# A change to a kernel

A Trainium2 kernel in raw Bass. Each change is traced through the code before it is run; then its result is given, and at the end why.

## The inputs

From the reference program:

~~~python
D_MODEL = 1024
BATCH = 1
SEQ = 1024
DEPTH = 1
DEC_BATCH = 8
DEC_SEQ = 8
PAST_LEN = 2048
PAGE_SIZE = 128
HEAD_DIM = 64
N_RWKV_HEADS = 8
RWKV_WIDTH = N_RWKV_HEADS * HEAD_DIM
N_Q_HEADS = 8
N_KV_HEADS = 2
GROUP = N_Q_HEADS // N_KV_HEADS
ATT_WIDTH = N_Q_HEADS * HEAD_DIM
KV_WIDTH = N_KV_HEADS * HEAD_DIM
MIX_WIDTH = RWKV_WIDTH + ATT_WIDTH
DECAY_LORA = 64
AAA_LORA = 64
GATE_LORA = 128
RWKV_COLS = 3 * RWKV_WIDTH + DECAY_LORA + AAA_LORA + GATE_LORA
IN_COLS = RWKV_COLS + ATT_WIDTH + 2 * KV_WIDTH
RWKV_SPLITS = (RWKV_WIDTH, 2 * RWKV_WIDTH, 3 * RWKV_WIDTH,
               3 * RWKV_WIDTH + DECAY_LORA, 3 * RWKV_WIDTH + DECAY_LORA + AAA_LORA)
WINDOW = 128
ROPE_THETA = 500000.0
ROPE_DIM = HEAD_DIM // 4
D_FF = 2816
N_ADA = 9
NORM_EPS = 1e-5
LNX_EPS = 64e-5
NEG_INF = -1e30
kernel_name = 'hymba_rwkv7_swa_sink_macaron_adaln_step'
~~~

The reference program's inputs, by name, type and shape:

~~~text
x_prompt: float32 [1, 1024, 1024]
x_sample: float32 [8, 8, 1024]
c_prompt: float32 [1, 1024]
c_sample: float32 [8, 1024]
state_wkv: float32 [1, 8, 8, 64, 64]
state_shift: float32 [1, 8, 1792]
cache_k: float32 [1, 8, 128, 2, 64]
cache_v: float32 [1, 8, 128, 2, 64]
w_ada: float32 [1, 1024, 9216]
b_ada: float32 [1, 9216]
norm_ffn1: float32 [1, 1024]
ffn1_w_gu: float32 [1, 1024, 5632]
ffn1_w_down: float32 [1, 2816, 1024]
norm_mix: float32 [1, 1024]
w_in: float32 [1, 1024, 2560]
mu_shift: float32 [1, 1792]
rwkv_w0: float32 [1, 512]
rwkv_w2: float32 [1, 64, 512]
rwkv_a0: float32 [1, 512]
rwkv_a2: float32 [1, 64, 512]
rwkv_g2: float32 [1, 128, 512]
rwkv_k_k: float32 [1, 512]
rwkv_k_a: float32 [1, 512]
rwkv_r_k: float32 [1, 8, 64]
ln_x_w: float32 [1, 512]
ln_x_b: float32 [1, 512]
attn_sinks: float32 [1, 8]
w_out: float32 [1, 1024, 1024]
norm_ffn2: float32 [1, 1024]
ffn2_w_gu: float32 [1, 1024, 5632]
ffn2_w_down: float32 [1, 2816, 1024]
norm_final: float32 [1024]
~~~

## The kernel

This version passes the check below. Parts that the changes do not touch are left out, as marked.

~~~python
from contextlib import ExitStack
import numpy as np
import concourse.bass as bass
from concourse import mybir
F32 = mybir.dt.float32
F32R = mybir.dt.float32r
ALU = mybir.AluOpType
ACT = mybir.ActivationFunctionType
AX = mybir.AxisListType
P = 128
D = 1024
KD = D // P
NP_TOK = 1024
NSEQ = 8
TSEQ = 8
NS_TOK = NSEQ * TSEQ
T = NP_TOK + NS_TOK
D_FF = 2816
N_ADA = 9
HD = 64
RW = 512
PAIRS = RW // P
U_COLS = 1792
UC = U_COLS // P
WINDOW = 128
EPS = 1e-5
LNX_EPS = 64e-5
# ... lines 28 to 34 stand in the diff
         ("rwkv_r_k", PAIRS), ("ln_x_w", PAIRS), ("ln_x_b", PAIRS)]
def row_starts(rows):
    at, out = 0, {}
# ... lines 38 to 44 left out
KB = 1024
# ... lines 46 to 50 left out
WT_AT = HL_AT + KD * TB
# ... lines 52 to 60 left out
def make_constants():
    p = np.arange(P)
    blk = (p[:, None] // HD) == (p[None, :] // HD)
    lo, lc = p % HD, np.arange(HD)
    out = {
# ... lines 66 to 68 left out
        "spread": (p[:, None, None] == 32 * np.arange(4)[None, :, None]).repeat(P, axis=2).reshape(P, 4 * P),
        "head_sum": blk * 1.0,
        "head_mean": blk / HD,
    }
    same = (lo[:, None] // TSEQ) == (lc[None, :] // TSEQ)
# ... lines 74 to 88 stand in the diff
    out["mask_p"] = np.where(ok, 0.0, -1e30)
    t, k = p[:, None] % TSEQ, np.arange(WINDOW + TSEQ)[None, :]
    row = 2 * np.arange(PAIRS)[:, None] + (p // HD)[None, :]
    out["to_rows"] = (row[:, :, None] == np.arange(8)).transpose(1, 0, 2).reshape(P, 8 * PAIRS)
# ... lines 93 to 119 left out
class Core:
    def __init__(self, nc, dram, ctx):
        self.nc, self.dram, self.ctx = nc, dram, ctx
        self.phase_sems = []
        self.psum = [ctx.enter_context(nc.psum_tensor(f"bank{i}", [P, 512], F32)) for i in range(8)]
# ... lines 125 to 157 left out
    def at(self, name, off, shape, dt=F32):
        assert off % 4 == 0 and off + 4 * int(np.prod(shape[1:])) <= END, name
        return self.nc.alloc_sbuf_tensor_at(name, shape, dt, offset=off)
    def c(self, name):
        a, n = CONST_COL[name]
        return self.const[:, a:a + n]
    def sem(self, name):
        sem = self.nc.alloc_semaphore(name)
        self.phase_sems.append(sem)
        return sem
# ... lines 168 to 175 left out
    def mod(self, i, k, s0=0, n=1):
# ... lines 177 to 181 left out
class Ada:
    def __init__(self, k, name, buffers, bank):
        self.k, self.bank = k, k.psum[bank]
        self.buffers = [k.at(f"{name}{j}", at, [P, 2, D]) for j, at in enumerate(buffers)]
        self.loaded = [k.sem(f"{name}_loaded{j}") for j in range(len(buffers))]
        self.used, self.rows, self.turned, self.added = (k.sem(f"{name}_{n}") for n in ("used", "rows", "turned", "added"))
        self.sems = (*self.loaded, self.used, self.rows, self.turned, self.added)
# ... lines 189 to 200 left out
    def turn(self, pe, n, out):
# ... lines 202 to 204 left out
        ins.then_inc(self.turned, 1)
    def copy(self, dve, n):
        dve.wait_ge(self.used, 4 * n + 4)
        dve.tensor_copy(self.k.mod_rows[:], self.bank[:, 0:256]).then_inc(self.rows, 1)
    def add(self, dve, n, i, out):
        k = self.k
        at = slice(KD * i, KD * i + KD) if isinstance(i, int) else bass.ds(KD * i, KD)
        dve.wait_ge(self.turned, n + 1)
        dve.tensor_tensor(k.mods[:, at, :].rearrange("p (j h) s -> p j h s", h=2),
                          out.rearrange("p (h j s) -> p j h s", h=2, j=4)[:, :, :, 0:9],
                          k.par1[:, at].rearrange("p (j h) -> p j h", h=2).unsqueeze(3).broadcast_to([P, 4, 2, 9]),
                          ALU.add).then_inc(self.added, 1)
        dve.drain()
def finish_mods(dve, k, i):
# ... lines 219 to 224 left out
    dve.drain()
class Norm:
    def __init__(self, k, name, i_shift, bank, sq_at, t_at, root_at):
        self.k, self.i_shift = k, i_shift
        self.bank = k.psum[bank:bank + NT]
# ... lines 230 to 233 left out
        (self.sq_done, self.sq_used, self.root_done, self.inv_done, self.spread_mm, self.t_done, self.hi_done,
         self.lo_even, self.lo_odd, self.samples_done) = (
            k.sem(f"{name}_{n}") for n in ("sq_done", "sq_used", "root_done", "inv_done", "spread_mm", "t_done",
# ... lines 237 to 240 left out
    def squares(self, act, t, j, after=None):
# ... lines 242 to 272 left out
    def step(self, dve, t, c):
# ... lines 274 to 276 left out
        if v >= 4:
            if c % 2:
                dve.wait_ge(self.lo_odd, (v - 3) // 2)
            else:
                dve.drain()
# ... lines 282 to 369 left out
        ins = pe.matmul(out, wl, rh, start=False, stop=(n == last))
# ... lines 371 to 379 left out
    ins = dve.scalar_tensor_tensor(x[:, a:a + np_], bank[:, 0:np_], gate[:, 0:1], x[:, a:a + np_], ALU.mult, ALU.add)
    if np_ < n:
        ins = dve.tensor_tensor(per_seq(scratch), per_seq(bank[:, np_:n]), over_tokens(gate[:, 1:9]), ALU.mult)
# ... lines 383 to 385 left out
class Inputs:
    NX = NP_TOK // P + 1
    def __init__(self, k, norm, ada):
        self.k, self.norm, self.ada, self.turned = k, norm, ada, k.psum[7][:, 256:512]
# ... lines 390 to 422 left out
        for names, tile, at in ((ROWS1, self.rows1, AT1), (ROWS2, self.rows2, AT2)):
# ... lines 424 to 429 left out
    def pe(self, pe):
        k, norm, ada, ident = self.k, self.norm, self.ada, self.k.c("ident")
# ... lines 432 to 532 left out
        self.hi, self.lo = [t[:, 0] for t in halves], [t[:, 1] for t in halves]
# ... lines 534 to 538 left out
        at = bass.ds(f, 1)
# ... lines 540 to 553 left out
        self.weight_in, self.x_final, self.turned, self.squared, self.root_done, self.inv_done, self.half_done, self.half_scaled, self.act_scaled, self.rows_done, self.y_out = (
            k.sem(f"y_{n}") for n in ("weight_in", "x_final", "turned", "squared", "root_done", "inv_done", "half_done", "half_scaled", "act_scaled", "rows_done", "y_out"))
# ... lines 556 to 654 left out
def ffn(k, name, w_gu, w_down, i_shift):
# ... lines 656 to 698 left out
    with nc.Block() as block:
        @block.sync
        def _(sp):
# ... lines 702 to 766 left out
        def _(pool):
# ... lines 768 to 807 left out
        def _(pe):
# ... lines 809 to 900 left out
            def last_group():
# ... lines 902 to 933 left out
                for n, out in enumerate((k.psum[0], k.psum[3])):
                    hi, lo = win.split_of(n)
# ... lines 936 to 952 left out
        def _(act):
# ... lines 954 to 1001 left out
        def _(dve):
# ... lines 1003 to 1149 left out
class InWeights:
    def __init__(self, k):
# ... lines 1152 to 1158 left out
        lo = [k.at(f"w_in_lo{j}", at, [P, KD, P], F32R) for j, at in enumerate((GATE_AT + 4 * KB, GATE_AT + 12 * KB, WT_AT + 44 * KB))]
        self.hi, self.lo = hi, lo
# ... lines 1161 to 1167 left out
        f, sem = WIN_ORDER[n], self.loaded[n % 2]
# ... lines 1169 to 1176 left out
    def low(self, pool, n):
        hi, lo = self.split_of(n)
# ... lines 1179 to 1184 left out
GATE_AT = R2_AT + TB + 4 * RW + 4 * PAIRS * P
# ... lines 1186 to 1197 left out
        ins = pe.matmul(bank[32 * t:32 * t + 8, 0:n], k.c("to_rows")[:, 8 * m:8 * m + 8], sq[:, a:a + n],
                        start=(m == 0), stop=(m == PAIRS - 1))
# ... lines 1200 to 1205 left out
        ins = row_to_heads(k, pe, banks[t], m, t, rows)
    return ins
def rwkv_keys(k, win, u_last, max_done, ss_done, t_done, o_done, kk_ready, last_done):
# ... lines 1209 to 1211 left out
    k.bon = k.at("bon", R1_AT, [P, PAIRS, T])
# ... lines 1213 to 1215 left out
    turned = k.psum[5][:, 0:256]
# ... lines 1217 to 1426 left out
def input_projection(k):
# ... lines 1428 to 1464 left out
    def at(n, t):
        return 2 * t + n + 1 if n < 2 else NT * n + t + 1
# ... lines 1467 to 1485 left out
    with k.nc.Block() as block:
        @block.sync
        def _(sp):
# ... lines 1489 to 1548 left out
        def _(pool):
# ... lines 1550 to 1562 left out
        def _(pe):
# ... lines 1564 to 1695 left out
        def _(act):
            def evac(n, t):
# ... lines 1698 to 1700 left out
                if f >= UC:
# ... lines 1702 to 1704 left out
                    else:
                        act.copy(dst, src[:, 0:width]).then_inc(q_free, 1)
# ... lines 1707 to 1724 left out
            def values_and_sinks():
                for g in range(2):
                    act.wait_ge(v_mm, g + 1)
                    act.copy(v_tok[:, 4 * g:4 * g + 4].rearrange("p b n -> p (b n)"), bank_t[g][:]).then_inc(v_done, 1)
                for g in range(2):
                    act.wait_ge(old_mm, g + 1)
                    act.copy(k_old[:, 4 * g:4 * g + 4].rearrange("p b n -> p (b n)"), bank_s[g][:]).then_inc(old_done, 1)
# ... lines 1732 to 1737 left out
                act.copy(k.k_rows[:], bank_o[:, 0:P]).then_inc(rows_done, 1)
# ... lines 1739 to 1751 left out
            def copy_turned(u):
# ... lines 1753 to 1756 left out
                for w in windows(b):
                    r = slice(0, TSEQ if b is None and w else P)
                    act.copy(probT[r, w].rearrange("p h n -> p (h n)"), bank_t[w][r, :]).then_inc(t_done, 1)
# ... lines 1760 to 1794 left out
            def copy_last(act):
                act.wait_ge(last_mm, 1)
                act.copy(k.last_rows[0:9 * UC, :], bank_t[1][0:9 * UC, 0:P]).then_inc(last_done, 1)
# ... lines 1798 to 1812 left out
        def _(dve):
# ... lines 1814 to 1817 left out
            def add_previous(n, t):
# ... lines 1819 to 1829 left out
                if t == 2:
# ... lines 1831 to 1833 left out
                    dve.scalar_tensor_tensor(z[:, NP_TOK:T:TSEQ], k.prev[:, f:NR:UC], mu, z[:, NP_TOK:T:TSEQ],
                                             ALU.mult, ALU.add).then_inc(z_done, 1)
# ... lines 1836 to 1841 left out
            def rope(c):
# ... lines 1843 to 1847 left out
                dve.drain()
                dve.tensor_tensor(k.qkv[:, c], k.qkv[:, c], rot[c % 2][:], ALU.add).then_inc(roped, 1)
            def masked(u):
# ... lines 1851 to 1861 left out
                dve.drain()
                dve.tensor_tensor(k.es[j], sink, k.mx[j], ALU.subtract)
                dve.tensor_scalar(k.neg_mx[j], k.mx[j], -1.0, None, ALU.mult).then_inc(max_done, 1)
            def normalised(u):
# ... lines 1866 to 1868 left out
                dve.drain()
                dve.reciprocal(k.sums[j], k.sums[j])
                dve.drain()
# ... lines 1872 to 1882 left out
            dve.drain().then_inc(prev_done, 1)
            for n in range(NC):
# ... lines 1885 to 1895 left out
                            dve.reciprocal(k.kk_rows[0:72, :], k.kk_rows[0:72, :]).then_inc(kk_ready, 1)
                if n + 2 < NC:
                    head(n + 2)
# ... lines 1899 to 1908 stand in the diff
HALVES = (slice(0, HD), slice(HD, P))
NCHUNK = NP_TOK // HD
def count(steps, done, name):
    return len(steps) * done + steps.index(name) + 1
class ChunkSet:
    def __init__(self, k, n, at):
        self.mb = k.at(f"mb{n}", at, [P, 2, PAIRS, HD])
        self.mk = k.at(f"mk{n}", at + 2 * KB, [P, 2, PAIRS, HD])
        self.vk_tok = k.at(f"vk_tok{n}", at + 4 * KB, [P, 2, PAIRS, HD])
        self.b_tok = k.at(f"b_tok{n}", at + 6 * KB, [P, PAIRS, HD])
        self.tt = k.at(f"tt{n}", at + 7 * KB, [P, PAIRS, HD])
        self.v_tok, self.k_tok = self.vk_tok[:, 0], self.vk_tok[:, 1]
# ... lines 1921 to 1931 stand in the diff
        return self.bank[1 - LOCAL_LEVELS.index(m) % 2]
def half(bank, n):
    return bank[:, 256 * n:256 * n + 256].rearrange("p (m j) -> p m j", m=PAIRS)
def by_kind(bank):
    return bank[:].rearrange("p (g m j) -> p g m j", g=2, m=PAIRS)
def heads_mm(pe, out, lhs, rhs, start=True, stop=True):
# ... lines 1938 to 1943 stand in the diff
        for r, other in zip(HALVES, reversed(HALVES)):
            ins = pe.matmul(out[other, m], lhs[r, m], rhs[r, m], start=(m == 0), stop=stop and m == PAIRS - 1)
    ins.then_inc(done, 1)
def heads_both(pe, straight, cross):
    (out, lhs, rhs, start, stop), (out_x, lhs_x, rhs_x, stop_x, done_x) = straight, cross
    for m in range(PAIRS):
        for r in HALVES:
            ins = pe.matmul(out[r, m], lhs[r, m], rhs[r, m], start=start and m == 0, stop=stop and m == PAIRS - 1)
        for r, other in zip(HALVES, reversed(HALVES)):
            ins_x = pe.matmul(out_x[other, m], lhs_x[r, m], rhs_x[r, m], start=(m == 0), stop=stop_x and m == PAIRS - 1)
    if done_x is not None:
        ins_x.then_inc(done_x, 1)
    return ins
# ... lines 1957 to 1960 left out
SAMPLE_CHUNK = NCHUNK
SAMPLE_LEVELS = (2, 4)
def rwkv_heads(k):
# ... lines 1964 to 1966 left out
    sets = [ChunkSet(k, n, R2_AT + 8 * KB * n) for n in range(3)] + [ChunkSet(k, 3, region_b)]
    streams = [Local(k, s, R2_AT + 24 * KB + 2 * KB * s) for s in range(2)]
    state, w_new, u_new = (k.at(n, slots[12] + KB * j, [P, PAIRS, HD]) for j, n in enumerate(("state", "w_new", "u_new")))
# ... lines 1970 to 1981 left out
    NI = NCHUNK // 2
    NE = NP_TOK // HD
    seq_pe, seq_act, state_done, state_zero = (k.sem(n) for n in ("seq_pe_steps", "seq_act_steps", "state_done", "state_zero"))
    w_begun, o_begun, s_begun = (k.sem(f"seq_{n}") for n in ("w_begun", "o_begun", "s_begun"))
    wkv_turned, wkv_rows, bonus_full = k.sem("wkv_turned"), k.sem("wkv_rows"), k.sem("bonus_full")
    (s_rows_in, s_turned, s_state_in, pad_done, decays_done, ends_done, kseq_done, bseq_done, s_w, s_w_new, s_u, s_u_new, s_o,
     s_o_done, s_back, s_back_done) = (
        k.sem(f"smp_{n}") for n in ("rows_in", "turned", "state_in", "pad_done", "decays_done", "ends_done", "kseq_done",
                                    "bseq_done", "w", "w_new", "u", "u_new", "o", "o_done", "back", "back_done"))
    (n_mean, n_dev, n_sq, n_sum, n_var, n_root, n_inv, n_back, n_scaled, n_bonus, n_out, n_hi, n_lo) = (
        k.sem(f"gns_{n}") for n in ("mean", "dev", "sq", "sum", "var", "root", "inv", "back", "scaled", "bonus", "out", "hi", "lo"))
# ... lines 1993 to 1998 left out
    w_ps, u_ps, o_ps, s_ps = (half(b, 0) for b in (bank_w, bank_u, bank_o, bank_s))
# ... lines 2000 to 2004 left out
    def a_of(c):
        return chunk(k.aa, 0, c)
    def b_of(c):
        return chunk(k.bb, 0, c)
    def r_of(c):
        return chunk(k.u, 0, c)
# ... lines 2011 to 2014 left out
    def last_step(c):
        return f"tt{SAMPLE_LEVELS[-1]}" if c == SAMPLE_CHUNK else LOCAL_LAST
# ... lines 2017 to 2022 left out
    def tokens(tensor, i):
        m, a, n, _ = unit(i)
        return tensor[:, m, a:a + n]
    def sample(tensor):
        return tensor[:, 0:PAIRS, NP_TOK:T]
    def work_bank(i):
        return k.psum[2 + i % 2]
    def gate_bank(i):
# ... lines 2031 to 2041 stand in the diff
            for src, dst in ((4, k_end), (None, b_end)):
                x = sample(k.bb) if src is None else k.u[:, src:src + PAIRS, NP_TOK:T]
# ... lines 2044 to 2057 stand in the diff
                if c % 2 and 0 <= m < PAIRS:
                    pool.wait_ge(state_done, 2 * m + 1)
                    pool.tensor_tensor(k.bon[:, m], k.bon[:, m], k.u[:, 8 + m], ALU.mult).then_inc(bonus_full, 1)
            first_inverse(streams[0], SAMPLE_CHUNK)
            pool.wait_ge(streams[0].pe, count(LOCAL_PE, NI, "tok"))
            pool.memset(a_pad[:], 0.0)
            pool.drain()
            for s in range(NSEQ):
                at = slice(NP_TOK + TSEQ * s, NP_TOK + TSEQ * s + TSEQ)
                ins = pool.tensor_copy(a_pad[:, :, s, TSEQ * s:TSEQ * s + TSEQ], k.aa[:, :, at])
            ins.then_inc(pad_done, 1)
            for m in range(PAIRS):
                ins = pool.tensor_tensor(decays[:, m], k.c("ident_folded").unsqueeze(1).broadcast_to([P, NSEQ, HD]),
                                         k.p_end[:, m, NE:].unsqueeze(2).broadcast_to([P, NSEQ, HD]), ALU.mult)
            ins.then_inc(decays_done, 1)
            def low_part(c):
                pool.wait_ge(att_hi, c + 1)
                if c == 2:
                    pool.wait_ge(seq_pe, count(SEQ_PE, NCHUNK - 1, "s"))
                pool.tensor_tensor(k.hl[:, 4 + c], k.qkv[:, c], k.hh[:, 4 + c].bitcast(F32), ALU.subtract).then_inc(att_lo, 1)
            def bonus(i):
                pool.wait_ge(f_scaled, i + 1)
                pool.tensor_tensor(tokens(k.u, i), tokens(k.u, i), tokens(k.bon, i), ALU.add).then_inc(f_bonus, 1)
# ... lines 2081 to 2086 left out
            pool.tensor_tensor(wo.lo[0][:], wo.first[:], wo.hi[0][:].bitcast(F32), ALU.subtract).then_inc(wo.lo_done, 1)
            pool.wait_ge(bias_done, PAIRS)
            for i in range(FSAMPLE):
# ... lines 2090 to 2092 left out
                if i == 9:
                    pool.wait_ge(n_scaled, 1)
                    pool.tensor_tensor(sample(k.u), sample(k.u), sample(k.bon), ALU.add).then_inc(n_bonus, 1)
            for i in range(FSAMPLE - 3, FSAMPLE):
                low(i)
                if i == FSAMPLE - 2:
                    pool.wait_ge(n_hi, 1)
                    pool.tensor_tensor(sample(k.hl), sample(k.u), sample(k.hh).bitcast(F32), ALU.subtract).then_inc(n_lo, 1)
        @block.tensor
        def _(pe):
            ident = k.c("ident")
            eye = k.c("ident_folded").unsqueeze(1).broadcast_to([P, PAIRS, HD])
# ... lines 2105 to 2111 stand in the diff
                if c == SAMPLE_CHUNK:
                    heads_mm(pe, out_b, b, ar).then_inc(st.pe, 1)
                    heads_mm(pe, out_k, kk, ar).then_inc(st.pe, 1)
                    return
                heads_both(pe, (out_b, b, ar, True, True), (out_k, kk, ar, True, st.pe)).then_inc(st.pe, 1)
            def turns(st, c):
                n = c // 2
                if c == SAMPLE_CHUNK:
                    pe.wait_ge(ends_done, 1)
                    pe.wait_ge(st.dve, count(LOCAL_DVE, n, "mask_b"))
                    heads_mm(pe, half(st.bank[0], 0), a_of(c), b_of(c))
                    heads_mm(pe, half(st.bank[0], 1), b_end, eye).then_inc(st.pe, 1)
                    pe.wait_ge(st.dve, count(LOCAL_DVE, n, "mask_k"))
                    heads_mm(pe, half(st.bank[1], 0), v_of(c), eye)
                    heads_mm(pe, half(st.bank[1], 1), k_end, eye).then_inc(st.pe, 1)
                    return
                pe.wait_ge(st.dve, count(LOCAL_DVE, n, "mask_k"))
                heads_both(pe, (half(st.bank[0], 0), a_of(c), b_of(c), True, True), (half(st.bank[1], 0), v_of(c), eye, True, None))
                heads_both(pe, (half(st.bank[0], 1), b_of(c), eye, True, True), (half(st.bank[1], 1), k_of(c), eye, True, st.pe)).then_inc(st.pe, 1)
            def value_w(c):
                return w_ps, sets[c % 4].mk[:, 0], sets[c % 4].v_tok, False, w_begun
            def value_o(c):
                return o_ps, sets[c % 4].v_tok, sets[c % 4].mk[:, 1], False, o_begun
            def value_s(c):
                return s_ps, sets[c % 4].k_tok, sets[c % 4].v_tok, False, s_begun
# ... lines 2137 to 2185 stand in the diff
                pe.wait_ge(s_begun, c + 1)
                heads_mm(pe, o_ps, u_new[:], cs.mb[:, 1], False, True).then_inc(seq_pe, 1)
                heads_mm(pe, s_ps, cs.b_tok[:], u_new[:], False, True).then_inc(seq_pe, 1)
            def state_in(m):
                if m == 0:
                    pe.wait_ge(s_rows_in, 16 * 2 * PAIRS)
                    pe.wait_ge(streams[0].dve, count(LOCAL_DVE, NI, last_step(SAMPLE_CHUNK)))
# ... lines 2193 to 2199 left out
            def sample_w():
                cs = sets[0]
                pe.wait_ge(s_state_in, PAIRS)
                pe.wait_ge(pad_done, 1)
                pe.wait_ge(seq_act, count(SEQ_ACT, NCHUNK - 1, "o"))
# ... lines 2205 to 2208 left out
            def sample_o_start():
                cs = sets[0]
                heads_mm(pe, o_ps, cs.v_tok, cs.mk[:, 1], True, False)
                for s in range(NSEQ):
                    at = slice(TSEQ * s, TSEQ * s + TSEQ)
# ... lines 2214 to 2219 stand in the diff
                heads_mm(pe, o_ps, u_new[:], sets[0].mb[:, 1], False, True).then_inc(s_o, 1)
            def sample_state(m):
                cs, out = sets[0], k.psum[m % 2]
# ... lines 2223 to 2234 left out
                    for r in HALVES:
                        ins = pe.matmul(out[r, HD * s:HD * s + HD], s_state[r, m, s], decays[r, m, s], start=False,
                                        stop=(s == NSEQ - 1))
# ... lines 2238 to 2244 stand in the diff
                pe.wait_ge(seq_act, count(SEQ_ACT, (a + n) // HD - 1, "o"))
                pe.matmul(work_bank(i)[:, 0:n], k.c("head_mean"), tokens(k.u, i), start=True, stop=True).then_inc(f_mean, 1)
            def sums(i):
                pe.wait_ge(f_sq, i + 1)
                if i == 0:
                    pe.wait_ge(state_done, NCHUNK)
# ... lines 2251 to 2264 left out
            def gate(i):
# ... lines 2266 to 2269 left out
                m, a, n, _ = unit(i)
                pe.matmul(gate_bank(i)[:, 0:n], g2[:, P * m:P * m + P], k.u[:, 13, a:a + n], start=True, stop=True
                          ).then_inc(f_gate, 1)
            def sample_mean():
                pe.wait_ge(s_o_done, 1)
                pe.matmul(half(bank_smp, 0), k.c("head_mean"), sample(k.u), start=True, stop=True).then_inc(n_mean, 1)
# ... lines 2276 to 2281 left out
            def sample_back():
                pe.wait_ge(n_inv, 1)
                for m in range(PAIRS):
                    pe.matmul(half(bank_smp, 1)[:, m], k.c("from_rows")[SROWS, P * m:P * m + P], rows[SROWS, 0:HD],
                              start=True, stop=True)
                for m in range(PAIRS):
                    ins = pe.matmul(half(bank_smp, 0)[:, m], g2[:, P * m:P * m + P], k.u[:, 13, NP_TOK:T], start=True, stop=True)
# ... lines 2289 to 2361 stand in the diff
            tt_step(st, c, 4)
            seq_so(NCHUNK - 1)
            mean(6)
# ... lines 2365 to 2395 left out
            for m in range(PAIRS):
                ins = pe.transpose(k.psum[1][0:HD, P * m:P * m + P], state[:, m], ident)
            ins.then_inc(wkv_turned, 1)
        @block.vector
        def _(dve):
# ... lines 2401 to 2408 stand in the diff
                dve.tensor_tensor(cs.mb[:], by_kind(st.bank[0]), causal(c), ALU.mult).then_inc(st.dve, 1)
# ... lines 2410 to 2431 stand in the diff
                dve.drain()
                dve.tensor_tensor(state[:], state[:], k.p_end[:, :, c:c + 1].broadcast_to([P, PAIRS, HD]), ALU.mult
                                  ).then_inc(state_done, 1)
# ... lines 2435 to 2449 left out
            def scaled(i):
                dve.wait_ge(f_back, i + 1)
                m, a, n, _ = unit(i)
# ... lines 2453 to 2464 left out
            def sample_norm(step):
                o = sample(k.u)
                if step == "dev":
                    dve.wait_ge(n_mean, 1)
                    dve.tensor_tensor(o, o, half(bank_smp, 0), ALU.subtract).then_inc(n_dev, 1)
# ... lines 2470 to 2476 left out
                elif step == "scaled":
                    dve.wait_ge(n_back, 1)
                    dve.tensor_tensor(o, o, half(bank_smp, 1), ALU.mult)
                    dve.drain()
                    dve.tensor_tensor(o, o, per_pair("ln_x_w"), ALU.mult).then_inc(n_scaled, 1)
                else:
                    dve.wait_ge(n_bonus, 1)
                    dve.tensor_tensor(o, o, half(bank_smp, 0), ALU.mult).then_inc(n_out, 1)
            dve.wait_ge(state_zero, 1)
            for i in range(NI):
                c0, c1 = 2 * i, 2 * i + 1
                s0, s1 = streams
                masks(s0, c0)
                masks(s1, c1)
                level1(s0, c0)
                level1(s1, c1)
# ... lines 2493 to 2505 stand in the diff
            masks(st, c)
            deviation(0)
            deviation(1)
            level1(st, c)
            x_step(st, c, 2)
# ... lines 2511 to 2523 left out
            dve.wait_ge(streams[0].tok, NI + 1)
# ... lines 2525 to 2540 left out
            gated(FSAMPLE - 2)
            gated(FSAMPLE - 1)
        @block.scalar
# ... lines 2544 to 2550 stand in the diff
            def seq_u(c):
                act.wait_ge(seq_pe, count(SEQ_PE, c, "u"))
                act.copy(u_new[:], u_ps).then_inc(seq_act, 1)
            def seq_o(c):
                act.wait_ge(seq_pe, count(SEQ_PE, c, "o"))
                act.copy(r_of(c), o_ps).then_inc(seq_act, 1)
# ... lines 2557 to 2565 left out
            def high(i):
                act.wait_ge(f_out, i + 1)
                act.copy(tokens(k.hh, i), tokens(k.u, i)).then_inc(f_hi, 1)
            def state_in(m):
                act.wait_ge(s_turned, m + 1)
                act.copy(four_banks(s_state, m), k.psum[m % 2][:]).then_inc(s_state_in, 1)
            def state_out(m):
                act.wait_ge(s_back, m + 1)
                act.copy(four_banks(out_rows, m), k.psum[m % 2][:]).then_inc(s_back_done, 1)
            def high_part(c):
                act.copy(k.hh[:, 4 + c], k.qkv[:, c]).then_inc(att_hi, 1)
            for i in range(NI):
                c0, c1 = 2 * i, 2 * i + 1
                s0, s1 = streams
                if i:
                    seq_w(c0 - 2)
                tok(s0, c0)
                if i:
                    seq_u(c0 - 2)
                tok(s1, c1)
                if i:
# ... lines 2587 to 2592 stand in the diff
                    act.wait_ge(bonus_full, m + 1)
                    act.activation(k.bon[:, m], k.bon[:, m], ACT.Identity, bias=k.p2("ln_x_b", m), scale=1.0).then_inc(bias_done, 1)
            seq_w(NCHUNK - 2)
            square(0)
            square(1)
            tok(streams[0], SAMPLE_CHUNK)
            seq_u(NCHUNK - 2)
            square(2)
            square(3)
            seq_o(NCHUNK - 2)
            high_part(0)
# ... lines 2604 to 2609 stand in the diff
            high_part(3)
            state_in(0)
            state_in(1)
# ... lines 2613 to 2618 left out
            act.copy(w_new[:], w_ps).then_inc(s_w_new, 1)
# ... lines 2620 to 2622 left out
            act.copy(u_new[:], half(bank_w, 1)).then_inc(s_u_new, 1)
            act.wait_ge(s_o, 1)
            act.copy(r_of(SAMPLE_CHUNK), o_ps).then_inc(s_o_done, 1)
# ... lines 2626 to 2628 left out
            act.copy(wo.hi[0][:], wo.first[:]).then_inc(wo.hi_done, 1)
# ... lines 2630 to 2641 left out
            act.copy(sample(k.hh), sample(k.u)).then_inc(n_hi, 1)
# ... lines 2643 to 2645 left out
            act.copy(wkv_rows_t[:].rearrange("p g j -> p (g j)"), k.psum[1][0:HD, :]).then_inc(wkv_rows, 1)
        @block.sync
        def _(sp):
            state_v = d["state_wkv"][0].rearrange("s (m h) i j -> m h i s j", h=2)
            out_v = d["sample_wkv"][0].rearrange("s (m h) i j -> m h i s j", h=2)
            for m in range(PAIRS):
# ... lines 2652 to 2658 stand in the diff
            sp.wait_ge(att_lo, PAIRS)
            sp.dma_start(k.x[:, 0:4], d["x_spill"][:, 0:4]).then_inc(k.x_back, 16)
            for m in range(PAIRS):
                sp.wait_ge(s_back_done, m + 1)
                for h, r in enumerate(HALVES):
# ... lines 2664 to 2689 left out
    for name, shape in OUTS:
# ... lines 2691 to 2695 left out
~~~

## The check

Each version is built for the chip and then run in the instruction-level simulator with its race detector on. The run must end, and the outputs must be finite and agree with the reference within bounds. A version can fail by a data race, a semaphore race, a deadlock, NaN or inf, wrong values, a read of memory that it has not written, or a refusal by the build. The simulator fills memory that was never written with NaN and refuses most reads of bytes that still belong to an earlier tile. The race detector takes semaphore waits and drains, with what follows from them, as order. Queue order serves between TensorE's matmuls and transposes, except in the row-tile case below; on another engine it does not order a compute instruction's write after an earlier compute instruction's read, whatever the distance. It also counts as data races, when nothing orders them, two engines on one PSUM bank and 32-partition quadrant, reads included; two matmuls from different row tiles of one tiling mode into one bank and quadrant; and two Pool instructions in which different Q7 cores both read or both write the same 16 partitions, the cores being counted from each operand's start partition. A wait on an engine's compute instruction covers its earlier compute instructions. Most reads of SBUF or PSUM bytes last written under another tensor's name are refused, padding included.

## Change 1, to the kernel above

~~~diff
--- before.py
+++ after.py
@@ -28,7 +28,8 @@
 TILES = [(0, 368), (368, 368), (736, 352)]
 TW = 368
 NT = len(TILES)
-LEVELS = (1, 2, 4, 8, 16, 32)
+LEVELS = (1, 2, 4, 8, 16)
+QB = 32
 ROWS1 = [("b_ada", N_ADA * KD), ("norm_ffn1", KD), ("norm_mix", KD), ("norm_ffn2", KD)]
 NORM_OF = {1: "norm_ffn1", 4: "norm_mix", 7: "norm_ffn2"}
 ROWS2 = [("mu_shift", UC), ("rwkv_w0", PAIRS), ("rwkv_a0", PAIRS), ("rwkv_k_k", PAIRS), ("rwkv_k_a", PAIRS),
@@ -74,15 +75,12 @@
     before, upto = lo[:, None] < lc[None, :], lo[:, None] <= lc[None, :]
     out["causal"] = np.concatenate([before, upto], axis=1)
     out["causal_s"] = np.concatenate([before & same, upto & same], axis=1)
+    out["ident_folded"] = out["ident"][:, 0:HD] + out["ident"][:, HD:P]
+    i, j = p[:, None] % QB, np.arange(QB)[None, :]
     for m in LEVELS:
-        t, s = lo[:, None] // m, lo[None, :] // m
-        out[f"lev{m}"] = blk & (t % 2 == 1) & (s == t - 1)
-    out["lev1T"] = out["lev1"].T
-    for name in [f"lev{m}" for m in LEVELS] + ["lev1T", "ident"]:
-        out[f"{name}_folded"] = out[name][:, 0:HD] + out[name][:, HD:P]
-    for m in LEVELS:
-        del out[f"lev{m}"]
-    del out["lev1T"]
+        out[f"lev{m}"] = (i // m % 2 == 1) & (j // m == i // m - 1)
+    out["lev1T"] = (j % 2 == 1) & (i == j - 1)
+    out["ident_block"] = i == j
     out["seq_of"] = (lo[:, None] // TSEQ) == np.arange(NSEQ)[None, :]
     q, k = p[:, None], np.arange(2 * WINDOW)[None, :]
     ok = (k - WINDOW <= q) & (q - (k - WINDOW) < WINDOW)
@@ -1899,10 +1897,11 @@
                 if 1 <= n <= 5:
                     rope(n - 1)
             keys_vector(dve)
-LOCAL_LEVELS = LEVELS[1:]
-LEVEL_STEPS = [f"{s}{m}" for m in LOCAL_LEVELS for s in ("x", "t", "tt") if (s, m) != ("t", LOCAL_LEVELS[-1])]
+BLOCK_LEVELS = LEVELS[1:]
+LOCAL_LEVELS = BLOCK_LEVELS + (QB,)
+LEVEL_STEPS = [f"{s}{m}" for m in BLOCK_LEVELS for s in ("x", "t", "tt")] + [f"x{QB}"]
 LOCAL_LAST = LEVEL_STEPS[-1]
-LOCAL_PE = ["gram_b", "gram_k", "gram_a", "tok"] + LEVEL_STEPS
+LOCAL_PE = ["gram_b", "gram_k", "gram_a", "tok"] + LEVEL_STEPS + [f"tt{QB}"]
 LOCAL_DVE = ["mask_b", "mask_k", "level1"] + LEVEL_STEPS
 SEQ_PE = ["w", "u", "o", "s"]
 SEQ_ACT = ["w", "u", "o"]
@@ -1921,11 +1920,10 @@
 class Local:
     def __init__(self, k, s, at):
         self.s = s
-        self.t = k.at(f"t{s}", at, [P, PAIRS, HD])
-        self.x = k.at(f"x{s}", at + KB, [P, PAIRS, HD])
+        self.t, self.x, self.tt = (k.at(f"{n}{s}", at + 512 * j, [P, PAIRS, QB]) for j, n in enumerate(("t", "x", "tb")))
         self.bank = [k.psum[2 * s + n] for n in range(2)]
-        self.pe, self.dve, self.tok, self.tt_done = (
-            k.sem(f"local{s}_{n}") for n in ("pe_steps", "dve_steps", "tok_done", "tt_done"))
+        self.pe, self.dve, self.tok, self.tt_done, self.whole = (
+            k.sem(f"local{s}_{n}") for n in ("pe_steps", "dve_steps", "tok_done", "tt_done", "whole_done"))
     def x_bank(self, m):
         return self.bank[LOCAL_LEVELS.index(m) % 2]
     def t_bank(self, m):
@@ -1938,6 +1936,14 @@
     for m in range(PAIRS):
         for r in HALVES:
             ins = pe.matmul(out[r, m], lhs[r, m], rhs[r, m], start=start and m == 0, stop=stop and m == PAIRS - 1)
+    return ins
+QUADS = [(slice(QB * q, QB * q + QB), slice(QB * (q % 2), QB * (q % 2) + QB)) for q in range(P // QB)]
+UPPER, LOWER = QUADS[0::2], QUADS[1::2]
+def blocks_mm(pe, out, lhs, rhs):
+    for m in range(PAIRS):
+        for r, cols in QUADS:
+            ins = pe.matmul(out[r, m, 0:QB], lhs[r, m, cols] if lhs.shape[-1] == HD else lhs[r, m], rhs[r, m],
+                            start=(m == 0), stop=(m == PAIRS - 1))
     return ins
 def heads_cross(pe, out, lhs, rhs, stop, done):
     for m in range(PAIRS):
@@ -2031,11 +2037,15 @@
         return k.psum[5 - i % 2]
     def sq_of(i):
         return sq[:, i % 4, 0:unit(i)[2]]
+    def in_blocks(name):
+        return k.c(name).unsqueeze(1).broadcast_to([P, PAIRS, QB])
     def per_pair(name):
         return k.par2[:, AT2[name]:AT2[name] + PAIRS].unsqueeze(2).broadcast_to([P, PAIRS, HD])
     with k.nc.Block() as block:
         @block.gpsimd
         def _(pool):
+            for cs in sets:
+                pool.memset(cs.tt[:], 0.0)
             pool.memset(state[:], 0.0).then_inc(state_zero, 1)
             pool.memset(rows[:], 1.0).then_inc(state_zero, 1)
             ends = k.p_end[:, :, NE:].unsqueeze(3).broadcast_to([P, PAIRS, NSEQ, TSEQ])
@@ -2044,14 +2054,18 @@
                 ins = pool.tensor_tensor(dst[:].rearrange("p m (s t) -> p m s t", t=TSEQ), x.rearrange("p m (s t) -> p m s t", t=TSEQ),
                                          ends, ALU.mult)
             ins.then_inc(ends_done, 1)
-            def folded(name):
-                return k.c(f"{name}_folded").unsqueeze(1).broadcast_to([P, PAIRS, HD])
             def first_inverse(st, c):
                 cs = sets[c % 4]
+                if c >= 2:
+                    pool.wait_ge(st.whole, c // 2)
                 pool.wait_ge(st.dve, count(LOCAL_DVE, c // 2, "mask_b"))
-                pool.tensor_tensor(cs.tt[:], cs.mb[:, 0], folded("lev1T"), ALU.mult)
+                if c == SAMPLE_CHUNK:
+                    for r, _ in UPPER:
+                        pool.memset(cs.tt[r, :, QB:HD], 0.0)
+                for r, cols in QUADS:
+                    pool.tensor_tensor(st.tt[r], cs.mb[r, 0, :, cols], in_blocks("lev1T")[r], ALU.mult)
                 pool.drain()
-                pool.tensor_tensor(cs.tt[:], cs.tt[:], folded("ident"), ALU.add).then_inc(st.tt_done, 1)
+                pool.tensor_tensor(st.tt[:], st.tt[:], in_blocks("ident_block"), ALU.add).then_inc(st.tt_done, 1)
             for c in range(NCHUNK):
                 first_inverse(streams[c % 2], c)
                 m = (c - 3) // 2
@@ -2105,7 +2119,7 @@
             def grams(st, c):
                 n = c // 2
                 if n >= 1:
-                    pe.wait_ge(st.dve, count(LOCAL_DVE, n - 1, LOCAL_LAST))
+                    pe.wait_ge(st.whole, n)
                 b, kk = b_of(c), k_of(c)
                 ar = a_and_r[:, :, 0:PAIRS, HD * c:HD * c + HD].rearrange("p g m j -> p m g j")
                 out_b, out_k = (bank[:].rearrange("p (g m j) -> p m g j", g=2, m=PAIRS) for bank in st.bank)
@@ -2137,49 +2151,54 @@
             def o_free(c):
                 if c:
                     pe.wait_ge(seq_act, count(SEQ_ACT, c - 1, "o"))
-            def x_step(st, c, m, cross=None):
+            def x_step(st, c, m):
                 n = c // 2
                 pe.wait_ge(st.dve, count(LOCAL_DVE, n, "level1" if m == 2 else f"t{m // 2}"))
-                out, lhs, rhs = half(st.x_bank(m), 0), sets[c % 4].mb[:, 0], st.t[:]
-                if cross is None:
-                    ins = heads_mm(pe, out, lhs, rhs)
-                else:
-                    ins = heads_both(pe, (out, lhs, rhs, True, True), cross)
-                ins.then_inc(st.pe, 1)
+                blocks_mm(pe, half(st.x_bank(m), 0), sets[c % 4].mb[:, 0], st.t[:]).then_inc(st.pe, 1)
             def t_step(st, c, m):
                 n = c // 2
                 pe.wait_ge(st.dve, count(LOCAL_DVE, n, f"x{m}"))
                 if m == 2:
                     pe.wait_ge(st.tok, n + 1)
                     pe.wait_ge(st.tt_done, n + 1)
-                heads_mm(pe, half(st.t_bank(m), 1), sets[c % 4].tt[:], st.x[:]).then_inc(st.pe, 1)
-            def tt_step(st, c, m, cross=None):
-                if m == LOCAL_LEVELS[-1]:
-                    pe.wait_ge(st.dve, count(LOCAL_DVE, c // 2, f"x{m}"))
-                out, lhs, rhs = half(st.x_bank(m), 0), st.x[:], sets[c % 4].tt[:]
-                if cross is None:
-                    ins = heads_mm(pe, out, lhs, rhs)
-                else:
-                    ins = heads_both(pe, (out, lhs, rhs, True, True), cross)
+                blocks_mm(pe, half(st.t_bank(m), 1), st.tt[:], st.x[:]).then_inc(st.pe, 1)
+            def tt_step(st, c, m):
+                blocks_mm(pe, half(st.x_bank(m), 0), st.x[:], st.tt[:]).then_inc(st.pe, 1)
+            def x_last(st, c):
+                pe.wait_ge(st.dve, count(LOCAL_DVE, c // 2, f"t{BLOCK_LEVELS[-1]}"))
+                out, lhs = half(st.x_bank(QB), 0), sets[c % 4].mb[:, 0]
+                for m in range(PAIRS):
+                    for (upper, _), (lower, cols) in zip(UPPER, LOWER):
+                        ins = pe.matmul(out[lower, m, 0:QB], lhs[upper, m, cols], st.t[upper, m], start=(m == 0), stop=(m == PAIRS - 1))
                 ins.then_inc(st.pe, 1)
-            def seq_w(c, cross=None):
-                cs, st = sets[c % 4], streams[c % 2]
+            def tt_last(st, c):
+                pe.wait_ge(st.dve, count(LOCAL_DVE, c // 2, LOCAL_LAST))
+                out = half(st.x_bank(QB), 0)
+                for m in range(PAIRS):
+                    for (upper, _), (lower, _) in zip(UPPER, LOWER):
+                        ins = pe.matmul(out[upper, m, 0:QB], st.x[lower, m], st.tt[lower, m], start=(m == 0), stop=(m == PAIRS - 1))
+                ins.then_inc(st.pe, 1)
+            def seq_w(c):
+                st = streams[c % 2]
                 if c == 0:
                     pe.wait_ge(state_zero, 2)
                 else:
                     pe.wait_ge(state_done, c)
                 pe.wait_ge(st.dve, count(LOCAL_DVE, c // 2, LOCAL_LAST))
                 pe.wait_ge(w_begun, c + 1)
-                if cross is None:
-                    ins = heads_mm(pe, w_ps, a_of(c), state[:], False, True)
-                else:
-                    ins = heads_both(pe, (w_ps, a_of(c), state[:], False, True), cross)
-                ins.then_inc(seq_pe, 1)
+                o_free(c)
+                heads_both(pe, (w_ps, a_of(c), state[:], False, True), value_o(c)).then_inc(seq_pe, 1)
+            def seq_from_state(c):
                 pe.wait_ge(o_begun, c + 1)
-                heads_mm(pe, o_ps, state[:], r_of(c), False, False)
+                heads_both(pe, (o_ps, state[:], r_of(c), False, False), value_s(c))
             def seq_u(c):
                 pe.wait_ge(seq_act, count(SEQ_ACT, c, "w"))
-                heads_mm(pe, u_ps, sets[c % 4].tt[:], w_new[:]).then_inc(seq_pe, 1)
+                pe.wait_ge(streams[c % 2].whole, c // 2 + 1)
+                straight = (u_ps, sets[c % 4].tt[:], w_new[:], True, True)
+                if c + 1 < NCHUNK:
+                    heads_both(pe, straight, value_w(c + 1)).then_inc(seq_pe, 1)
+                else:
+                    heads_mm(pe, *straight).then_inc(seq_pe, 1)
             def seq_so(c):
                 cs = sets[c % 4]
                 pe.wait_ge(seq_act, count(SEQ_ACT, c, "u"))
@@ -2214,6 +2233,7 @@
                     heads_mm(pe, o_ps[:, :, at], s_state[:, :, s], r_of(SAMPLE_CHUNK)[:, :, at], False, False)
             def sample_u():
                 pe.wait_ge(s_w_new, 1)
+                pe.wait_ge(streams[0].whole, NI + 1)
                 heads_mm(pe, half(bank_w, 1), sets[0].tt[:], w_new[:]).then_inc(s_u, 1)
             def sample_o_end():
                 pe.wait_ge(s_u_new, 1)
@@ -2238,7 +2258,7 @@
                 ins.then_inc(s_back, 1)
             def mean(i):
                 if i < 2:
-                    pe.wait_ge(streams[1].dve, count(LOCAL_DVE, NI - 1, LOCAL_LAST))
+                    pe.wait_ge(streams[1].whole, NI)
                 else:
                     pe.wait_ge(f_dev, i - 1)
                 m, a, n, _ = unit(i)
@@ -2289,73 +2309,66 @@
                 ins.then_inc(n_back, 1)
             for i in range(NI):
                 c0, c1 = 2 * i, 2 * i + 1
+                p, q = c0 - 2, c1 - 2
                 s0, s1 = streams
                 grams(s0, c0)
                 grams(s1, c1)
                 if i:
-                    seq_w(c0 - 2, value_s(c0 - 2))
+                    seq_w(p)
                 turns(s0, c0)
                 if i:
-                    seq_u(c0 - 2)
+                    seq_from_state(p)
+                    seq_u(p)
                 turns(s1, c1)
-                p, q = c0 - 2, c1 - 2
                 if i:
-                    x_step(s0, c0, 2, value_w(q))
                     seq_so(p)
-                else:
-                    x_step(s0, c0, 2)
+                x_step(s0, c0, 2)
                 x_step(s1, c1, 2)
                 t_step(s0, c0, 2)
                 t_step(s1, c1, 2)
                 tt_step(s0, c0, 2)
                 tt_step(s1, c1, 2)
+                x_step(s0, c0, 4)
+                x_step(s1, c1, 4)
                 if i:
-                    o_free(q)
-                    x_step(s0, c0, 4, value_o(q))
-                    pe.wait_ge(state_done, q)
-                    x_step(s1, c1, 4, value_s(q))
-                else:
-                    x_step(s0, c0, 4)
-                    x_step(s1, c1, 4)
+                    seq_w(q)
                 for m in (4, 8, 16):
                     if m > 4:
                         x_step(s0, c0, m)
                         x_step(s1, c1, m)
-                    if i and m == 8:
-                        seq_w(q)
                     if i and m == 16:
+                        seq_from_state(q)
                         seq_u(q)
                     t_step(s0, c0, m)
                     t_step(s1, c1, m)
                     tt_step(s0, c0, m)
                     tt_step(s1, c1, m)
-                x_step(s0, c0, 32)
-                x_step(s1, c1, 32)
+                x_last(s0, c0)
+                x_last(s1, c1)
+                tt_last(s0, c0)
+                tt_last(s1, c1)
                 if i:
                     seq_so(q)
-                tt_step(s0, c0, 32, value_w(c0))
-                o_free(c0)
-                tt_step(s1, c1, 32, value_o(c0))
+                else:
+                    heads_cross(pe, *value_w(0))
             st, c = streams[0], SAMPLE_CHUNK
             grams(st, c)
-            seq_w(NCHUNK - 2, value_s(NCHUNK - 2))
+            seq_w(NCHUNK - 2)
             mean(0)
             mean(1)
             turns(st, c)
+            seq_from_state(NCHUNK - 2)
             seq_u(NCHUNK - 2)
-            x_step(st, c, 2, value_w(NCHUNK - 1))
+            x_step(st, c, 2)
             mean(2)
             mean(3)
             seq_so(NCHUNK - 2)
             t_step(st, c, 2)
             tt_step(st, c, 2)
-            o_free(NCHUNK - 1)
-            heads_cross(pe, *value_o(NCHUNK - 1))
-            pe.wait_ge(state_done, NCHUNK - 1)
-            heads_cross(pe, *value_s(NCHUNK - 1))
             seq_w(NCHUNK - 1)
             mean(4)
             x_step(st, c, 4)
+            seq_from_state(NCHUNK - 1)
             seq_u(NCHUNK - 1)
             mean(5)
             t_step(st, c, 4)
@@ -2401,8 +2414,6 @@
             def causal(c):
                 name = "causal_s" if c == SAMPLE_CHUNK else "causal"
                 return k.c(name).rearrange("p (g j) -> p g j", g=2).unsqueeze(2).broadcast_to([P, 2, PAIRS, HD])
-            def folded(name):
-                return k.c(f"{name}_folded").unsqueeze(1).broadcast_to([P, PAIRS, HD])
             def masks(st, c):
                 n, cs = c // 2, sets[c % 4]
                 dve.wait_ge(st.pe, count(LOCAL_PE, n, "gram_b"))
@@ -2410,22 +2421,24 @@
                 dve.wait_ge(st.pe, count(LOCAL_PE, n, "gram_k"))
                 dve.tensor_tensor(cs.mk[:], by_kind(st.bank[1]), causal(c), ALU.mult).then_inc(st.dve, 1)
             def level1(st, c):
-                n, cs = c // 2, sets[c % 4]
-                dve.wait_ge(st.pe, count(LOCAL_PE, n, "gram_a"))
-                dve.tensor_tensor(st.t[:], half(st.bank[0], 0), folded("lev1"), ALU.mult)
-                dve.tensor_copy(cs.b_tok[:], half(st.bank[0], 1))
+                dve.wait_ge(st.pe, count(LOCAL_PE, c // 2, "gram_a"))
+                for r, cols in QUADS:
+                    dve.tensor_tensor(st.t[r], half(st.bank[0], 0)[r, :, cols], in_blocks("lev1")[r], ALU.mult)
                 dve.drain()
-                dve.tensor_tensor(st.t[:], st.t[:], folded("ident"), ALU.add).then_inc(st.dve, 1)
+                dve.tensor_tensor(st.t[:], st.t[:], in_blocks("ident_block"), ALU.add).then_inc(st.dve, 1)
             def x_step(st, c, m):
                 dve.wait_ge(st.pe, count(LOCAL_PE, c // 2, f"x{m}"))
-                dve.tensor_tensor(st.x[:], half(st.x_bank(m), 0), folded(f"lev{m}"), ALU.mult).then_inc(st.dve, 1)
+                out = half(st.x_bank(m), 0)[:, :, 0:QB]
+                if m == QB:
+                    dve.tensor_copy(st.x[:], out).then_inc(st.dve, 1)
+                else:
+                    dve.tensor_tensor(st.x[:], out, in_blocks(f"lev{m}"), ALU.mult).then_inc(st.dve, 1)
             def t_step(st, c, m):
                 dve.wait_ge(st.pe, count(LOCAL_PE, c // 2, f"t{m}"))
-                dve.tensor_tensor(st.t[:], st.t[:], half(st.t_bank(m), 1), ALU.add).then_inc(st.dve, 1)
+                dve.tensor_tensor(st.t[:], st.t[:], half(st.t_bank(m), 1)[:, :, 0:QB], ALU.add).then_inc(st.dve, 1)
             def tt_step(st, c, m):
-                tt = sets[c % 4].tt
                 dve.wait_ge(st.pe, count(LOCAL_PE, c // 2, f"tt{m}"))
-                dve.tensor_tensor(tt[:], tt[:], half(st.x_bank(m), 0), ALU.add).then_inc(st.dve, 1)
+                dve.tensor_tensor(st.tt[:], st.tt[:], half(st.x_bank(m), 0)[:, :, 0:QB], ALU.add).then_inc(st.dve, 1)
             def new_state(c):
                 dve.wait_ge(seq_pe, count(SEQ_PE, c, "s"))
                 dve.tensor_tensor(state[:], state[:], s_ps, ALU.add)
@@ -2493,13 +2506,14 @@
                 for m in LOCAL_LEVELS:
                     x_step(s0, c0, m)
                     x_step(s1, c1, m)
-                    if m != LOCAL_LEVELS[-1]:
-                        t_step(s0, c0, m)
-                        t_step(s1, c1, m)
+                    if m == QB:
+                        break
+                    t_step(s0, c0, m)
+                    t_step(s1, c1, m)
+                    if i and m == 2:
+                        new_state(c0 - 2)
                     tt_step(s0, c0, m)
                     tt_step(s1, c1, m)
-                    if i and m == 2:
-                        new_state(c0 - 2)
                 if i:
                     new_state(c1 - 2)
             st, c = streams[0], SAMPLE_CHUNK
@@ -2544,7 +2558,19 @@
         def _(act):
             def tok(st, c):
                 act.wait_ge(st.pe, count(LOCAL_PE, c // 2, "tok"))
-                act.copy(sets[c % 4].vk_tok[:], by_kind(st.bank[1])).then_inc(st.tok, 1)
+                act.copy(sets[c % 4].vk_tok[:], by_kind(st.bank[1]))
+                act.copy(sets[c % 4].b_tok[:], half(st.bank[0], 1)).then_inc(st.tok, 1)
+            def diagonal(st, c):
+                act.wait_ge(st.dve, count(LOCAL_DVE, c // 2, f"tt{SAMPLE_LEVELS[-1] if c == SAMPLE_CHUNK else BLOCK_LEVELS[-1]}"))
+                for r, cols in QUADS:
+                    ins = act.copy(sets[c % 4].tt[r, :, cols], st.tt[r])
+                if c == SAMPLE_CHUNK:
+                    ins.then_inc(st.whole, 1)
+            def corner(st, c):
+                act.wait_ge(st.pe, count(LOCAL_PE, c // 2, f"tt{QB}"))
+                for r, _ in UPPER:
+                    ins = act.copy(sets[c % 4].tt[r, :, QB:HD], half(st.x_bank(QB), 0)[r, :, 0:QB])
+                ins.then_inc(st.whole, 1)
             def seq_w(c):
                 act.wait_ge(seq_pe, count(SEQ_PE, c, "w"))
                 act.copy(w_new[:], w_ps).then_inc(seq_act, 1)
@@ -2587,6 +2613,11 @@
                     seq_o(c0 - 2)
                     seq_w(c1 - 2)
                     seq_u(c1 - 2)
+                diagonal(s0, c0)
+                diagonal(s1, c1)
+                corner(s0, c0)
+                corner(s1, c1)
+                if i:
                     seq_o(c1 - 2)
                 if NI - PAIRS <= i:
                     m = i - (NI - PAIRS)
@@ -2604,6 +2635,7 @@
             seq_w(NCHUNK - 1)
             high_part(1)
             seq_u(NCHUNK - 1)
+            diagonal(streams[0], SAMPLE_CHUNK)
             seq_o(NCHUNK - 1)
             act.wait_ge(pad_done, 1)
             high_part(2)
@@ -2652,7 +2684,7 @@
                 for h, r in enumerate(HALVES):
                     sp.dma_start(rows_in[r, m], state_v[m, h]).then_inc(s_rows_in, 16)
             sp.dma_start(g2[:], d["rwkv_g2"][0]).then_inc(g2_in, 16)
-            sp.wait_ge(streams[0].dve, count(LOCAL_DVE, NI, last_step(SAMPLE_CHUNK)))
+            sp.wait_ge(streams[0].whole, NI + 1)
             wo.load(sp, 1, 1, wo.raw[1])
             sp.wait_ge(s_turned, PAIRS)
             wo.load(sp, 0, 0, wo.first)
~~~

### Trace

1. Hunks in order.
- `LEVELS` loses 32; `QB = 32`; `lev*`, `lev1T`, `ident_block` become [128, 32] constants.
- `LOCAL_PE`: 4 + 13 + `tt32` = 18 steps. `LOCAL_DVE`: 3 + 13 = 16, ending in `x32`.
- `Local`: `t`, `x`, `tt` are [P, 4, 32]; new semaphore `whole`.
- `QUADS`, `UPPER`, `LOWER`, `blocks_mm`: 32×32 matmuls.
- Pool: memset of each `cs.tt`; `first_inverse` writes `st.tt` per quadrant.
- PE: `grams`, `mean`, `sample_u`, `seq_u` wait on `whole`; `x_last`, `tt_last`, `seq_from_state` are new; the cross groups move.
- DVE: `level1` works per quadrant and loses the `b_tok` copy; `new_state` moves earlier.
- ACT: `tok` copies `b_tok` from `st.bank[0]`; `diagonal` and `corner` are new.
- SP: the `wo.load` waits on `whole`.

2. Space and counts. Each `Local` tile is 4·32·4 = 512 bytes; three fill 1536 of the 2048 bytes per stream. For a prompt chunk PE increments `st.pe` twice in `grams`, twice in `turns`, 12 times over m = 2, 4, 8, 16, then in `x_last` and `tt_last`: 18. DVE gives 2 + 1 + 12 + 1 = 16. Both agree with the lists. `whole` rises once per chunk in `corner`, so 8 per stream, plus the sample `diagonal`: `NI + 1` = 9 on stream 0, the value `sample_u` and SP ask for.

3. Banks. `LOCAL_LEVELS` = (2, 4, 8, 16, 32), so `x_bank` is bank 0, 1, 0, 1, 0 of the stream and `t_bank` the other. Stream 0 owns `psum[0]`, `psum[1]`.

4. The moved `b_tok` copy, chunk 0, stream 0. In `turns`:
- The first `heads_both` writes `half(st.bank[0], 0)` and `half(st.bank[1], 0)` with `done_x = None` and no increment.
- The second writes the two upper halves; `ins_x.then_inc(done_x, 1)` and the returned `ins` both increment `st.pe`. So values 3 ("gram_a") and 4 ("tok") come from the last four matmuls of `turns`, at m = 3: 3 from the straight one, 4 from the cross one two matmuls later.
- DVE `level1` waits `st.pe >= 3`, then reads `half(st.bank[0], 0)[r, :, cols]` in four instructions, covering all four quadrants of `psum[0]`.
- ACT `tok` waits `st.pe >= 4`, copies `st.bank[1]`, then runs `act.copy(sets[c % 4].b_tok[:], half(st.bank[0], 1))`, all 128 partitions of `psum[0]`.

5. Does anything order the ACT read of bank 0 against the DVE reads of bank 0?
- ACT at i = 0 runs `tok(s0, 0)` first in the loop; its only printed wait is on `st.pe`. Value 4 follows PE's wait on DVE `mask_k` (value 2), which precedes `level1` (value 3). So ACT is after `masks` and not after `level1`.
- In the other direction, DVE's `level1` waits only on PE value 3, which depends on nothing ACT does for this chunk. `st.tok` is waited on by PE in `t_step` at m = 2, much later.
- At i = 3 the ACT wait ahead of `tok(s0, 6)` is `seq_w(4)`, on a `seq_pe` value raised before `turns(s0, 6)`; it cannot cover `level1(s0, 6)`.
- Before the change DVE alone read bank 0 here (the removed `dve.tensor_copy(cs.b_tok[:], ...)`) and ACT alone read bank 1. Now two engines read one bank in the same quadrants, in different columns. The Trainium skill, "PSUM — Partial Sum Buffer", states that a ScalarE read and a VectorE read of one bank and quadrant collide even at disjoint columns, and the check counts exactly that as a data race. It is present on every chunk, starting at chunk 0.

6. The same copy against PE. `x_step(st, c, 2)` waits only for DVE `level1`, then `blocks_mm` writes `half(st.x_bank(2), 0)`, bank 0, all quadrants. The wait `pe.wait_ge(st.tok, n + 1)` comes only afterwards, in `t_step`. It protected bank 1 (`t_bank(2)`), the only bank ACT used to read. So PE's write into `psum[0]` is also unordered with ACT's `b_tok` read: a second conflict from the same line.

7. Row tiles in `blocks_mm`. The four matmuls per m use row tiles 0, 32, 64, 96 and write output quadrants 0..3 of one bank; each quadrant is written by one row tile only, so the rule on bank and quadrant is not met. Across steps on bank 0: `tt_step(8)` writes quadrant q from row tile q; `x_last` writes quadrants 1, 3 from row tiles 0, 2. `x_last` waits for DVE `t16`, which waited for PE `t16`, later than `tt8` on PE, and that covers it. `tt_last` writes quadrants 0, 2 from row tiles 1, 3, after DVE `x32`. Closed.

8. `start=(m == 0)` in `blocks_mm`: each quadrant's first matmul clears that quadrant's bits in the bank; m = 1..3 write other columns (64m..64m+31) with clear bits and overwrite. The values are right.

9. DVE `x_step` at `QB` copies all four quadrants of bank 0, though `x_last` wrote only 1 and 3. Quadrants 0, 2 hold the `tt8` product in columns 0:32, written and finite, and `tt_last` reads `st.x[lower]` only. `corner` reads bank 0 after PE `tt32`, which follows DVE `x32`; `grams` of the next chunk waits `st.whole >= n`. No overlap there.

10. `st.tt` lifetime. Pool rewrites it for chunk c after `st.whole >= c // 2`, raised by the last `corner` copy, which covers the earlier `diagonal` reads and follows `tt_last`. `tt_last` reads `st.tt` after DVE `x32`, which covers DVE's `tt16` add. `diagonal` waits on `tt16`. The initial memsets of `cs.tt` precede Pool's drain and `tt_done`, which reaches ACT through PE `t2` and DVE. The lower-left block stays zero.

11. Pool quadrant instructions in `first_inverse`. The four `tensor_tensor` each start at their own quadrant and use cores 0, 1 counted from the start; they touch disjoint partitions. The full add after `pool.drain()` reads partitions 32..47 with core 2, and the drain orders it after core 0's write. The next `first_inverse` reads `in_blocks("lev1T")[r]` by the same cores and reads `cs.mb` of another set. For the sample chunk, the memset of `cs.tt[64:96]` uses cores 0, 1 where the opening memset used 4, 5, with many drains between. None of this changes the ranking.

12. Deadlock, first trips. PE `seq_w(0)` at i = 1 needs `w_begun >= 1`, raised by `heads_cross(pe, *value_w(0))` at i = 0. `seq_u(0)` needs `whole >= 1` from `corner` at i = 0. `seq_w(1)` needs `state_done >= 1`, raised after DVE `t_step(2)`, which needs only earlier PE steps. ACT `seq_o(q)` follows `corner`, as `seq_so(q)` follows `tt_last`. No cycle shows. The definitions of `bank_w`, `bank_u`, `bank_o`, `bank_s` are left out.

13. Weighing. The build appears to have room and legal operands; 32×32 tiles at partitions 0, 32, 64, 96 match the tile positions the Trainium skill, "TensorE: Matmul & The Clock Gate", allows. The first certain fault is the `b_tok` copy on ACT out of `st.bank[0]`, unordered with DVE's `level1` reads and PE's `x_step(2)` writes on that bank. It arises at chunk 0 on every schedule, before any value could be compared. The forecast is a data race reported as a PSUM bank conflict.

Verdict before the run: it fails with a data race (chance of passing: 4 in 100).

### Result

The version failed with a data race.

~~~text
RaceCondition: Serialization hazard (Pool instruction with Q7 core 2 reading SBUF partitions 32-47 then Pool instruction with Q7 core 0 reading SBUF partitions 32-47): the earlier instruction is Pool instruction #141 and engine Pool is only synchronized with Pool instructions through #138 when the current instruction issues; two Q7 cores both reading, or both writing, the same 16 SBUF partitions at the same time can corrupt data and hang the Pool engine (seen on trn2 hardware). Make the Pool engine wait for the earlier instruction's completion before it issues the current one.
Earlier instruction:
I-8010 :  PL TensorTensor out=[dt.float32@b_end_7992_set:[[256, 128], [1, 256]]] in=[dt.float32@bb_4220_set+1024:[[4352, 128], [1088, 4], [1, 64]], dt.float32@p_end_53_set+16:[[96, 128], [24, 4], [1, 8], [0, 8]]] op=AluOpType.mult  update:S[smp_ends_done]++1
Current instruction:
I-8013 :  PL TensorTensor out=[dt.float32@tb0_7972_set+4096:[[128, 32], [1, 128]]] in=[dt.float32@mb0_7950_set+16416:[[512, 32], [64, 4], [1, 32]], dt.float32@const_49_set+86017:[[2641, 32], [0, 4], [1, 32]]] op=AluOpType.mult 
~~~

## Trying a fix

Pool #141, I-8010, is the full-width `ALU.mult` into `b_end`; its core 2 reads partitions 32-47. I-8013 is the second quadrant of `first_inverse`: `mb0` and `lev1T` start at partition 32, so its core 0 reads 32-47. The wait on `mask_b` concerns DVE, and Pool is synchronized only through #138. The new quadrant loop brings this; step 11 looked only past the first call's drain. The closing full-width add of each call meets the next call's quadrants likewise, as do full memsets and the sample's `cs.tt` memset. One drain ahead of both covers every call. Steps 5 and 6 found a separate fault, `b_tok` read on ACT from `st.bank[0]`; a `st.tok` wait in `level1` orders it before DVE's reads and hence before `x_step`'s writes.

~~~diff
--- before.py
+++ after.py
@@ -2060,4 +2060,5 @@
                     pool.wait_ge(st.whole, c // 2)
                 pool.wait_ge(st.dve, count(LOCAL_DVE, c // 2, "mask_b"))
+                pool.drain()
                 if c == SAMPLE_CHUNK:
                     for r, _ in UPPER:
@@ -2423,4 +2424,5 @@
             def level1(st, c):
                 dve.wait_ge(st.pe, count(LOCAL_PE, c // 2, "gram_a"))
+                dve.wait_ge(st.tok, c // 2 + 1)
                 for r, cols in QUADS:
                     dve.tensor_tensor(st.t[r], half(st.bank[0], 0)[r, :, cols], in_blocks("lev1")[r], ALU.mult)
~~~

The drain completes every full-width Pool instruction before the quadrant ones, and the existing drain orders the return. `st.tok` rises once per chunk, on the last ACT copy, so `c // 2 + 1` is right, up to 9 for the sample. ACT reaches `tok` without needing this chunk's `level1`, also behind `square(0)` and `square(1)`, whose deviations come earlier on DVE. No space or count changes. What remains is a further hidden fault in the left-out lines or the moved cross groups. Chance of passing: 77 in 100.

The patched version passed the check.

The run confirms that the Pool pair and whatever it hid are gone in the check; the patched version was not run on a chip. Both lines cure: the drain orders full-width Pool work before the quadrants. The `st.tok` wait, not tested alone, gives up the overlap of `level1` with ACT's `tok`; copying `b_tok` on DVE again would also do. What `square(0)` and `square(1)` wait on is left out, so the forecast guessed there.

One sentence of the try goes too far. The closing add of an even chunk does meet the next call's quadrants. The add of an odd chunk is already ordered before the next call: PE's `t_step` at m = 2 on stream 1 waits on `tt_done` for it, and the `streams[0].whole` that the next call waits on rises only after PE's later `tt_last(s0, c0)`. That holds for the sample call too, so its `cs.tt` memset met no unordered add. Of the opening memsets, those of `cs.tt` and `state` are within #138 and ordered; only the one of `rows` comes after it. The full-width `k.bon` multiplies, which the try does not name, do run unordered before the calls for chunks 4, 6, 8 and 10, and the drain covers them.

## Why change 1 failed

The check counts Q7 cores from each operand's start partition, and races two different cores reading, or both writing, the same 16 partitions, even of different tensors. Before the change the multiply spanned all 128 partitions, so each core kept its own partitions and no drain was needed ahead of it. The only wait between them for chunk 0, on `st.dve`, covers Pool only through `pool.memset(state[:], 0.0)`, #138, because DVE waits for `state_zero >= 1` before its masks. The multiply into `b_end` comes three instructions later.

The message says such a pair can corrupt data and hang Pool, as seen on trn2.

The trace in hindsight. The outcome was reached by another cause. Steps 4-6 and 13 blamed ACT's `b_tok` copy from `st.bank[0]`. That conflict follows from the code but was not reported, and no run tested it alone; the patched version keeps the copy on ACT and orders it with the `st.tok` wait in `level1`.

Step 11 stood at the fault: it counted cores from the start partition, but never compared the quadrant multiplies with the earlier 128-partition instructions. "None of this changes the ranking" is false.

Step 13's "The first certain fault is the `b_tok` copy" is false: the Pool pair came first. Its forecast of a report naming a PSUM bank conflict is false too. Step 12 left the sequential banks unseen. The run of the patched version confirms that the build accepts the 32×32 operands and that no deadlock arises.

To carry over. When a change splits a Pool compute instruction into slices that start at different partitions, count the Q7 cores from each operand's start. Wherever different cores of two Pool instructions both read or both write the same 16 partitions, look for a drain or a wait, direct or through other engines, that orders the two, against the instructions before the slice as well as after, whatever tensors they touch.
